# A change to a kernel

A Trainium2 kernel in raw Bass. Each change is traced through the code before it is run; then its result is given, and at the end why.

## The inputs

From the reference program:

~~~python
D_MODEL = 1024
BATCH = 1
SEQ = 1024
DEPTH = 1
PLE_DIM = 256
BRANCH_WIDTH = D_MODEL // 2
HEAD_DIM = 128
RET_HEADS = BRANCH_WIDTH // HEAD_DIM
GDN_HEADS = BRANCH_WIDTH // HEAD_DIM
LRU_WIDTH = BRANCH_WIDTH
LRU_BLOCKS = 8
LRU_C = 8.0
CONV_WIDTH = 4
CHUNK = 64
N_BRANCHES = 3
ROPE_BASE = 10000.0
N_EXPERTS = 64
TOP_K = 8
N_GROUPS = 8
TOPK_GROUPS = 4
EXPERT_FF = 256
SHARED_FF = 256
ROUTED_SCALE = 2.5
MOE_BLOCK = 256
LN_EPS = 1e-5
DN_ALPHA = (2 * DEPTH) ** 0.25
DN_BETA = (8 * DEPTH) ** -0.25
IN_SPLITS = (BRANCH_WIDTH, BRANCH_WIDTH, BRANCH_WIDTH, BRANCH_WIDTH,
             3 * BRANCH_WIDTH, BRANCH_WIDTH, GDN_HEADS, GDN_HEADS,
             LRU_WIDTH, LRU_WIDTH,
             N_BRANCHES * D_MODEL)
D_IN = sum(IN_SPLITS)
kernel_name = 'hybrid_ret_gdn_rglru_moe_deepnorm'
~~~

The reference program's inputs, by name, type and shape:

~~~text
x: float32 [1, 1024, 1024]
p: float32 [1, 1, 1024, 256]
ln_in_g: float32 [1024]
ln_in_b: float32 [1024]
w_in: float32 [1, 1024, 8200]
b_in: float32 [1, 8200]
ret_norm_g: float32 [1, 512]
ret_norm_b: float32 [1, 512]
gdn_conv_w: float32 [1, 4, 1536]
gdn_a_log: float32 [1, 4]
gdn_dt_bias: float32 [1, 4]
gdn_norm_g: float32 [1, 128]
lru_conv_w: float32 [1, 4, 512]
lru_conv_b: float32 [1, 512]
lru_w_r: float32 [1, 8, 64, 64]
lru_b_r: float32 [1, 512]
lru_w_i: float32 [1, 8, 64, 64]
lru_b_i: float32 [1, 512]
lru_lambda: float32 [1, 512]
w_branch: float32 [1, 3, 512, 1024]
w_out: float32 [1, 1024, 1024]
ln1_g: float32 [1, 1024]
ln1_b: float32 [1, 1024]
router_w: float32 [1, 1024, 64]
router_b: float32 [1, 64]
exp_w_gu: float32 [1, 64, 1024, 512]
exp_w_down: float32 [1, 64, 256, 1024]
sh_w_gu: float32 [1, 1024, 512]
sh_w_down: float32 [1, 256, 1024]
ple_w_e: float32 [1, 256, 1024]
ple_w_g: float32 [1, 1024, 1024]
ple_b_g: float32 [1, 1024]
ln2_g: float32 [1, 1024]
ln2_b: float32 [1, 1024]
~~~

## The kernel

This version passes the check below. Parts that the changes do not touch are left out, as marked.

~~~python
import math
from contextlib import ExitStack
import numpy as np
import concourse.bass as bass
from concourse import mybir
F32 = mybir.dt.float32
I32 = mybir.dt.int32
ALU = mybir.AluOpType
ACT = mybir.ActivationFunctionType
AX = mybir.AxisListType
P = 128
SEQ = 1024
D = 1024
NT = SEQ // P
KD = D // P
W = 512
H = 4
CH = W // P
HALF = 512
HP = P // 2
NE = 64
FF = 256
# ... lines 23 to 35 left out
ALPHA = 2.0 ** 0.25
# ... lines 37 to 45 left out
COLS = {}
def _col_plan():
    at = 0
# ... lines 49 to 55 left out
CONSTS = {}
def rank_rows(r):
    for last, rows in ((2, 216), (4, 192), (8, 176), (16, 168), (24, 152), (32, 144), (36, 136)):
# ... lines 59 to 61 left out
def place_order():
# ... lines 63 to 65 left out
    at = {r: (i + 0.5) / len(double) for i, r in enumerate(double)}
# ... lines 67 to 71 left out
def _const_plan():
    at = 0
# ... lines 74 to 81 left out
def constant_table():
    out = np.zeros((P, N_CONSTS), np.float32)
    def put(name, a):
        at, n = CONSTS[name]
# ... lines 86 to 114 left out
def chained(eng, sem, start=0):
# ... lines 116 to 121 left out
ARENA = 53000
def build(nc, a, out):
    ctx = ExitStack()
    with ctx:
        stage_sems = []
        def sem(name):
            stage_sems.append(nc.alloc_semaphore(name=name))
            return stage_sems[-1]
        A = ctx.enter_context(nc.sbuf_tensor("arena", [P, ARENA], F32))
        PS = ctx.enter_context(nc.psum_tensor("banks", [P, 8, 512], F32))
# ... lines 132 to 140 left out
        def carve(n, at=None):
            at0 = top[0] if at is None else at
            if at is None:
                top[0] += n
            assert at0 + n <= ARENA, (at0, n)
            return A[:, at0:at0 + n]
        cst = carve(N_CONSTS)
        cols = carve(N_COLS)
        def const(name):
            at, n = CONSTS[name]
            return cst[:, at:at + n]
        def col(name, i, n=1):
            at, _ = COLS[name]
# ... lines 154 to 158 left out
        hT = carve(KD * SEQ).rearrange("p (k s) -> p k s", k=KD)
# ... lines 160 to 165 left out
        o_w = [nc.alloc_semaphore(name=f"o_w{i}") for i in range(2)]
# ... lines 167 to 171 left out
        G_RING = base + 3 * CH * PADS + 2 * NT * W
        G_Y = G_RING + 2 * KD * W
        L_RAW = ARENA - CH * PADS - CH * SEQ
        L_YL = ARENA - CH * SEQ
        O_W = ARENA - KD * D
# ... lines 177 to 181 left out
        wo = [carve(KD * HALF, O_W + j * KD * HALF).rearrange("p (k n) -> p k n", k=KD) for j in range(2)]
        R_GROUPS = (C_RQ, C_RK, C_RV, C_RG, C_LX, C_LG)
        G_GROUPS = (C_QKV, C_QKV + W, C_QKV + 2 * W, C_GG)
        def lay(start, end):
            at = [start]
# ... lines 187 to 198 left out
        def ln_stats(v, link, src, st, mv, t):
            for j in range(2):
                link(nc.vector.bn_stats(st[:, t, j, :], src[:, t, j * HALF:(j + 1) * HALF]))
            return nc.vector.bn_aggr(mv[:, t, :], st[:, t, :, :])
        def ln_apply(link, dst, t, mv, rstd, g_row, b_row):
            link(nc.vector.scalar_tensor_tensor(dst[:, t, :], dst[:, t, :], mv[:, t, 0:1], g_row, ALU.subtract, ALU.mult))
            return nc.vector.scalar_tensor_tensor(dst[:, t, :], dst[:, t, :], rstd[:, t:t + 1], b_row, ALU.mult, ALU.add)
# ... lines 206 to 279 left out
        def ret_tensor(pe):
# ... lines 281 to 287 left out
            def turn_tile(t):
                pe.wait_ge(a_h, t + 1)
                for j in range(2):
                    i = 2 * t + j
                    if i >= 4:
                        pe.wait_ge(a_hT, i - 3)
                    for c in range(4):
                        k = 4 * j + c
                        last = nc.tensor.transpose(PS[:, 4 + i % 4, c * P:(c + 1) * P], h_in[:, t, k * P:(k + 1) * P], ident)
                    last.then_inc(a_tp, 1)
# ... lines 298 to 328 left out
            def tile_in(t):
# ... lines 330 to 343 left out
                for hh in range(H):
                    hs = slice(hh * P, (hh + 1) * P)
# ... lines 346 to 348 left out
            for t in range(NT):
# ... lines 350 to 354 left out
                for hh in range(H):
                    hs = slice(hh * P, (hh + 1) * P)
# ... lines 357 to 364 left out
                for hh in range(H):
                    hs = slice(hh * P, (hh + 1) * P)
# ... lines 367 to 377 left out
                for hh in range(H):
                    hs = slice(hh * P, (hh + 1) * P)
                    last = nc.tensor.transpose(PS[:, 7, hs], on_r[:, hs], ident)
                last.then_inc(r_to, 1)
        def ret_scalar(act):
# ... lines 383 to 387 left out
            for i in range(2 * NT):
                t, j = i // 2, i % 2
                act.wait_ge(a_tp, i + 1)
                nc.scalar.activation(hT[:, 4 * j:4 * j + 4, t * P:(t + 1) * P],
                                     PS[:, 4 + i % 4, :].rearrange("p (c s) -> p c s", c=4), ACT.Copy).then_inc(a_hT, 1)
# ... lines 393 to 410 left out
            def turned(t):
# ... lines 412 to 415 left out
                nc.scalar.activation(qTs, PS[:, 2, :], ACT.Copy).then_inc(r_qT, 1)
                act.wait_ge(r_tk, t + 1)
                nc.scalar.activation(kTs, PS[:, 3, :], ACT.Copy).then_inc(r_kT, 1)
            turned(0)
            for t in range(NT):
# ... lines 421 to 427 left out
                for hh in range(H):
                    hs = slice(hh * P, (hh + 1) * P)
# ... lines 430 to 432 left out
        def ret_vector(v):
# ... lines 434 to 438 left out
            def apply(t):
                v.wait_ge(a_rstd, 2 * t + 3)
                ln_apply(link, h_in, t, mv_in, rstd_in, g_row_in, b_row_in).then_inc(a_h, 1)
# ... lines 442 to 446 left out
            for t in range(NT):
                v.wait_ge(a_x[t // 2], 16)
                ln_stats(v, link, h_in, st_in, mv_in, t).then_inc(a_stat, 1)
# ... lines 450 to 480 left out
            for t in range(NT):
# ... lines 482 to 487 left out
                if t + 1 < NT:
                    v.wait_ge(r_dS, t + 1)
                    for hh in range(H):
                        hs = slice(hh * P, (hh + 1) * P)
# ... lines 492 to 564 left out
        (l_par, l_chain, l_z, l_exp, l_lam, l_xc, l_gate, l_gev, l_mz, l_th, l_a, l_in, l_sq,
         l_y, l_st) = (sem("l_" + n) for n in (
# ... lines 567 to 572 left out
        S = [X[:, i, :] for i in range(2)]
# ... lines 574 to 580 left out
        PAIRS = KD // 2
        UNITS = PAIRS * 3
# ... lines 583 to 602 left out
        (g_par, g_grp, g_job, g_ev, g_chain, g_cv, g_si, g_sqr, g_rows, g_rowsb, g_small, g_nea, g_bae, g_act, g_ssn, g_rn, g_sm, g_cum,
         g_cume, g_exp, g_fac, g_one) = (sem("g_" + n) for n in (
             "par", "grp", "job", "ev", "chain", "cv", "si", "sqr", "rows", "rows_sb", "small", "nea", "bae", "act", "ssn", "rn", "sm",
             "cum", "cume", "exp", "fac", "one"))
        p_bc = [sem(f"p_broadcast{i}") for i in range(3)]
        (p_tk, p_tv, p_fb, p_rt, p_rs, p_rd, p_kq, p_kk, p_kbT, p_em, p_eg, p_Ee, p_k, p_v, p_B, p_at, p_qd, p_X0) = (sem("p_" + n) for n in (
            "tk", "tv", "factor_cols", "rows_turned", "rows_in_sbuf", "rows_out", "kq", "kk", "kbT", "em", "eg", "Ee", "k", "v", "B", "at", "qd", "X0"))
        (i_M, i_P, i_Pc, i_U, i_X, i_T, i_Tc, i_Td) = (sem("i_" + n) for n in ("mask", "P", "Pc", "U", "X", "T", "Tc", "Td"))
        BY_BLOCK = (LEVELS - 2) * NT
        (c_wT, c_wTc, c_vn, c_vnc, c_o, c_dS, c_S, c_sq, c_ss, c_rs, c_on, c_to, c_y) = (sem("c_" + n) for n in (
# ... lines 613 to 850 left out
        def gdn_scalar(act):
            def evacuate(job):
                c, half = job // 2, job % 2
                act.wait_ge(g_job, job + 1)
                hs = slice(half * HALF, (half + 1) * HALF)
# ... lines 856 to 907 left out
            nc.scalar.activation(row_sb, PS[0:2 * NT * H, 3, P:2 * P], ACT.Copy).then_inc(p_rs, 1)
# ... lines 909 to 922 left out
            def turned(i):
                act.wait_ge(i_T, i - BY_BLOCK + 1)
                nc.scalar.activation(Xt[:, i % NT, :], PS[:, i % 2, :], ACT.Copy).then_inc(i_Td, 1)
            for i in range(NT, LEVELS * NT + 2):
                if i < LEVELS * NT:
# ... lines 928 to 932 left out
                    if i < (LEVELS - 1) * NT:
                        nc.scalar.activation(Pm[i % 2], PS[:, 2 + i % 2, :], ACT.Copy).then_inc(i_Pc, 1)
                    else:
                        nc.scalar.activation(Pm[i % 2][HP:P, 0:H * HP], PS[HP:P, 2 + i % 2, 0:H * HP], ACT.Copy).then_inc(i_Pc, 1)
                if BY_BLOCK <= i - 2 < (LEVELS - 1) * NT:
                    turned(i - 2)
            def w_rows(t):
# ... lines 940 to 942 left out
                nc.scalar.activation(nwT[t % 2], PS[:, 2, :], ACT.Copy).then_inc(c_wTc, 1)
            act.wait_ge(p_qd, NT)
            w_rows(0)
            for t in range(NT):
# ... lines 947 to 949 left out
                nc.scalar.activation(vnew[t % 2], PS[:, 3, :], ACT.Copy).then_inc(c_vnc, 1)
# ... lines 951 to 956 left out
        def gdn_vector(v):
# ... lines 958 to 1000 left out
            def conv(c):
# ... lines 1002 to 1007 left out
                dst = ctmp[c % 2]
# ... lines 1009 to 1032 left out
            def row_factors():
# ... lines 1034 to 1036 left out
                nc.vector.tensor_tensor(kdf, gl, gcC, ALU.subtract).then_inc(g_cume, 1)
# ... lines 1038 to 1070 left out
            def first_level(t):
                v.wait_ge(i_M, t + 1)
                nc.vector.tensor_tensor(heads(Xt[:, t, :]), eye4, heads(Bt[t % 2]), ALU.subtract).then_inc(p_X0, 1)
# ... lines 1074 to 1107 left out
            for i in range(NT, LEVELS * NT):
# ... lines 1109 to 1112 left out
                if s < LEVELS - 1:
                    nc.vector.tensor_tensor(X[:, t, :], X[:, t, :], PS[:, 4 + i % 2, :], ALU.subtract).then_inc(i_X, 1)
                else:
                    dst = heads(Xt[0:HP, t, :])[:, :, HP:P]
                    nc.vector.tensor_tensor(dst, dst, PS[0:HP, 4 + i % 2, 0:H * HP].rearrange("p (h c) -> p h c", h=H),
                                            ALU.subtract).then_inc(i_X, 1)
# ... lines 1119 to 1199 left out
        mT = carve(KD * SEQ).rearrange("p (k s) -> p k s", k=KD)
# ... lines 1201 to 1210 left out
        br_v = take(HALF)
# ... lines 1212 to 1221 left out
        m_y2 = sem("m_y_lru")
        m_y = sem("m_y_ret")
        m_clear = sem("m_cleared")
        m_p, m_b, m_act, m_dve, m_t, m_s, m_acc, m_chain, m_bc, m_bd, m_bt, m_bs = (sem("m_" + n) for n in (
# ... lines 1226 to 1235 left out
        def mix_sync(sp):
# ... lines 1237 to 1242 left out
            for j, last in ((0, 4), (1, 6)):
                sp.wait_ge(m_p, 7 * (UNITS - 1) + last)
                sp.dma_start(wo[j], wv[:, :, j * HALF:(j + 1) * HALF]).then_inc(o_w[j], 16)
        def gate_product(pe, i, idx, lhs, rhs):
            g = 7 * i + idx
            if g >= 4:
                pi, pidx = (g - 4) // 7, (g - 4) % 7
                if pidx == 0:
                    pe.wait_ge(m_act, 5 * pi + 1)
                else:
                    pe.wait_ge(m_dve, 7 * pi + (0, 1, 2, 3, 5, 6, 7)[pidx])
# ... lines 1254 to 1257 left out
            last.then_inc(m_p, 1)
        def branch_product(pe, i, idx, lhs, rhs):
            g = 7 * i + idx
            if g >= 4:
                pi, pidx = (g - 4) // 7, (g - 4) % 7
                if pidx == 0:
                    pe.wait_ge(m_bc, pi + 1)
                else:
                    pe.wait_ge(m_bd, 7 * pi + (0, 1, 2, 3, 5, 6, 7)[pidx])
# ... lines 1267 to 1312 left out
        def mix_scalar(act):
# ... lines 1314 to 1316 left out
            for i in range(UNITS):
# ... lines 1318 to 1322 left out
                act.wait_ge(m_p, 7 * i + 1)
                if i:
                    act.wait_ge(m_acc, 4 * i)
                nc.scalar.activation(sg[0, 1], PS[:, 7 * i % 4, :], ACT.Copy).then_inc(m_act, 1)
# ... lines 1327 to 1331 left out
                nc.scalar.activation(br[0, 1], PS[:, 4 + 7 * i % 4, :], ACT.Copy).then_inc(m_bc, 1)
        def weight_sums(v, i, which):
            w = wm[i % 2]
            S1, S2, S3, S4 = WS
            dst, x, y, op = {1: (S1, quarter(w, 1, 0), quarter(w, 1, 1), ALU.add),
# ... lines 1337 to 1343 left out
            nc.vector.tensor_tensor(dst, x, y, op).then_inc(m_s, 1)
        def branch_weight_sums(v, i):
# ... lines 1346 to 1352 left out
            nc.vector.tensor_tensor(S2, S1, branch_quarter(w, 0, 0), ALU.subtract).then_inc(m_bs, 1)
            nc.vector.tensor_tensor(S3, branch_quarter(w, 0, 0), branch_quarter(w, 1, 0), ALU.subtract).then_inc(m_bs, 1)
            v.wait_ge(m_bs, 4 * i + 2)
            nc.vector.tensor_tensor(S4, branch_quarter(w, 0, 1), S2, ALU.subtract).then_inc(m_bs, 1)
        def branch_token_sums(v, b):
# ... lines 1358 to 1364 left out
            nc.vector.tensor_tensor(T1, branch_tokens(n, 0, 1), branch_tokens(n, 0, 0), ALU.subtract).then_inc(m_bt, 1)
            v.wait_ge(m_bt, 4 * b + 1)
            nc.vector.tensor_tensor(T2, branch_tokens(n, 1, 1), T1, ALU.subtract).then_inc(m_bt, 1)
            nc.vector.tensor_tensor(T3, branch_tokens(n, 1, 1), branch_tokens(n, 0, 1), ALU.subtract).then_inc(m_bt, 1)
            v.wait_ge(m_bt, 4 * b + 2)
            nc.vector.tensor_tensor(T4, branch_tokens(n, 1, 0), T2, ALU.subtract).then_inc(m_bt, 1)
        def mix_vector(v):
            link = chained(v, m_chain, 1)
            T1, T2, T3, T4 = TS
            for k in range(4):
                nc.vector.tensor_tensor(T2[:, k, :], tokens(1, 1)[:, k, :], T1[:, k, :], ALU.subtract).then_inc(m_t, 1)
            weight_sums(v, 0, 3)
            nc.vector.tensor_tensor(T3, tokens(1, 1), tokens(0, 1), ALU.subtract).then_inc(m_t, 1)
            weight_sums(v, 0, 4)
            v.wait_ge(m_t, 4)
            nc.vector.tensor_tensor(T4, tokens(1, 0), T2, ALU.subtract).then_inc(m_t, 1)
            for i in range(UNITS):
                if i == 2:
                    v.wait_ge(m_clear, 1)
                def add(idx, dst, src):
                    v.wait_ge(m_p, 7 * i + idx + 1)
                    nc.vector.tensor_tensor(dst, src, PS[:, (7 * i + idx) % 4, :], ALU.add).then_inc(m_dve, 1)
# ... lines 1387 to 1400 left out
                if i + 1 < UNITS:
                    for which in (1, 2, 3, 4):
                        weight_sums(v, i + 1, which)
                def branch_add(idx, dst, src):
                    v.wait_ge(m_b, 7 * i + idx + 1)
                    nc.vector.tensor_tensor(dst, src, PS[:, 4 + (7 * i + idx) % 4, :], ALU.add).then_inc(m_bd, 1)
                def gated(q, added):
                    c, half = BLOCKS[q]
                    v.wait_ge(m_act, 5 * i + 2 + q)
                    v.wait_ge(m_bd, 7 * i + added)
                    dst = mT[:, i % PAIRS * 2 + c, half * HALF:(half + 1) * HALF]
                    if i < PAIRS:
                        nc.vector.tensor_tensor(dst, br[c, half], sg[c, half], ALU.mult).then_inc(m_acc, 1)
                    else:
                        link(nc.vector.tensor_tensor(br[c, half], br[c, half], sg[c, half], ALU.mult))
                        v.wait_ge(m_acc, 4 * (i - PAIRS) + q + 1)
                        nc.vector.tensor_tensor(dst, dst, br[c, half], ALU.add).then_inc(m_acc, 1)
                v.wait_ge(m_bc, i + 1)
                branch_add(1, br_v, br[0, 1])
                branch_add(2, br[0, 0], br[0, 1])
                v.wait_ge(m_bd, 7 * i + 1)
                branch_add(3, br[1, 0], br_v)
                gated(0, 2)
                v.wait_ge(m_bd, 7 * i + 3)
                branch_add(4, br[1, 1], br[1, 0])
                branch_add(4, br_v, br_v)
# ... lines 1427 to 1429 left out
                v.wait_ge(m_bd, 7 * i + 5)
                branch_add(6, br[0, 1], br_v)
                gated(3, 7)
                if i + 1 < UNITS:
# ... lines 1434 to 1436 left out
        def mix_gpsimd(pool):
            pool.wait_ge(m_b, 1)
            pool.wait_ge(m_acc, 1)
# ... lines 1440 to 1444 left out
        with nc.Block() as block:
# ... lines 1446 to 1471 left out
            R3, R3_END = O_W, ARENA - 540
# ... lines 1473 to 1479 left out
            take = lay(R2, R3)
            g_row, b_row = take(D), take(D)
            st = take(NT * 12).rearrange("p (t j s) -> p t j s", t=NT, j=2)
            mv = take(NT * 2).rearrange("p (t s) -> p t s", t=NT)
            rstd = take(NT)
# ... lines 1485 to 1488 left out
            E_GU = R2 + 3264
            assert E_GU == R2 + 2 * D + NT * 15 + KD * NE + NE + NT * NG * NG + NT
            sh_gu = take(KD * 2 * FF).rearrange("p (k n) -> p k n", k=KD)
            sh_dn = take(2 * D).rearrange("p (f n) -> p f n", f=2)
            E_ROWS = E_GU + KD * 2 * FF + 2 * D
# ... lines 1494 to 1511 left out
            assert CONSTS["level"][0] + 2 * D <= CONSTS["ranks"][0]
            wg = carve(KD * D, base).rearrange("p (j k n) -> p j k n", j=2, k=KD)
            take = lay(R3, R3_END)
# ... lines 1515 to 1518 left out
            pg = [carve(HALF, R3 + i * HALF) for i in range(2)]
            GU, DN = KD * 2 * FF, 2 * D
            NS = NE - 1
            gu = [carve(GU, at).rearrange("p (k n) -> p k n", k=KD) for at in (E_GU, base, base + GU, hT_at, hT_at + GU)]
            dn = [carve(DN, at).rearrange("p (f n) -> p f n", f=2) for at in [E_GU + GU] + [AC + i * DN for i in range(RING - 1)]]
            sl, hidT = ([carve(2 * rank_rows(0), R2 + (2 * n + i) * 2 * rank_rows(0)) for i in range(2)] for n in range(2))
            rows_at = lay(E_ROWS, R3)
# ... lines 1526 to 1531 left out
            assert 8 * rank_rows(0) <= 2 * D and rank_rows(0) <= 224
            xT = [carve(X_SIZE, R3 + 2048 + i * X_SIZE) for i in range(2)]
            yoA = [carve(D, at) for at in (R3, R2 + 2 * D)]
            yoB = [carve(D, at) for at in (R3 + D, R3 + 2048 + 2 * X_SIZE)]
            assert 2048 + 2 * X_SIZE + D <= 2 * SEQ + NT * PLE + 2 * SEQ + D
            take = lay(R3 + 2 * SEQ + NT * PLE + 2 * SEQ + D, R3_END)
# ... lines 1538 to 1542 left out
            n_stats = carve(NT * 12, R2 + 2 * D).rearrange("p (t j s) -> p t j s", t=NT, j=2)
            n_mv = carve(NT * 2, R2 + 2 * D + NT * 12).rearrange("p (t s) -> p t s", t=NT)
            n_rs = carve(NT, R2 + 2 * D + NT * 14)
            o_par, o_h = sem("o_params"), [sem(f"o_h{i}") for i in range(2)]
            o_job, o_res, o_chain, o_stat, o_rstd, o_n, o_tp, o_hT, o_st = (sem("o_" + n) for n in (
                "job", "res", "chain", "stat", "rstd", "norm", "tp", "hT", "st"))
# ... lines 1549 to 1554 stand in the diff
            f_gu, f_sl, f_up, f_hid, f_dn, f_acc, f_tp, f_pT, f_pl, f_lg, f_sg, f_pr, f_chain, f_sl2, f_slq, f_stp, f_int = (
                sem("f_" + n) for n in ("gu", "sl", "up", "hid", "dn", "acc", "tp", "pT", "pl", "lg", "sg", "pr", "chain",
                                        "slots_in", "slots_quad", "slots_t", "slots_int"))
            f_st = [sem(f"f_st{i}") for i in range(NT // 2)]
            x_wg, x_wd = ([sem(f"x_w{n}{i}") for i in range(RING)] for n in "gd")
            x_inA, x_inB = ([sem(f"x_in{n}{i}") for i in range(2)] for n in "AB")
            (x_gate, x_xt, x_xa, x_xv, x_g, x_u, x_sl, x_hid, x_dn, x_ya, x_yv, x_out) = (sem("x_" + n) for n in (
                "gate", "xt", "xa", "xv", "g", "u", "sl", "hid", "dn", "ya", "yv", "out"))
            (s_w, s_idx, s_in, s_gate, s_xt, s_xe, s_gu, s_sl, s_hid, s_dn, s_y, s_out) = (sem("s_" + n) for n in (
                "w", "idx", "in", "gate", "xt", "xe", "gu", "sl", "hid", "dn", "y", "out"))
            x_ht, x_hc = sem("x_hid_turned"), sem("x_hid_columns")
            x_clean = sem("x_clean")
            n_go, n_par, n_in = sem("n_go"), sem("n_par"), [sem(f"n_in{i}") for i in range(NT)]
            n_chain, n_stat, n_rstd, n_out, n_st, n_mean, n_sq = (sem("n_" + n) for n in (
                "chain", "stat", "rstd", "out", "st", "mean", "square"))
# ... lines 1570 to 1604 left out
            def _(sp):
# ... lines 1606 to 1608 left out
                sp.dma_start(h[:, 0:4, :], h_d[:, 0:4, :]).then_inc(o_h[0], 16)
                sp.wait_ge(m_b, 7 * UNITS)
                sp.dma_start(h[:, 4:NT, :], h_d[:, 4:NT, :]).then_inc(o_h[1], 16)
                sp.dma_start(g_row, row("ln1_g", 0, D)).then_inc(o_par, 16)
                sp.dma_start(b_row, row("ln1_b", 0, D)).then_inc(o_par, 16)
                sp.dma_start(wr, a["router_w"].rearrange("(k p) e -> p k e", p=P)).then_inc(e_par, 16)
                sp.dma_start(rb, row("router_b", 0, NE)).then_inc(e_par, 16)
                sp.wait_ge(m_acc, 4 * UNITS)
                sp.dma_start(ltg, a["before"].rearrange("(a n) -> a n", a=1).broadcast_to([P, NT * NG * NG])).then_inc(e_par, 16)
                sp.dma_start(tok_id, a["token_id"]).then_inc(e_par, 16)
                sp.dma_start(sh_gu, a["sh_w_gu"].rearrange("(k p) n -> p k n", p=P)).then_inc(f_w, 16)
                sp.dma_start(sh_dn, a["sh_w_down"].rearrange("(f p) n -> p f n", p=P)).then_inc(f_w, 16)
                def permuted_out(t):
                    sp.wait_ge(o_perm, t + 1)
# ... lines 1623 to 1629 stand in the diff
                for j in range(2):
                    sp.dma_start(wg[:, j, :, :], wg_v[:, :, j * HALF:(j + 1) * HALF]).then_inc(f_wg, 16)
                permuted_out(NT - 2)
                permuted_out(NT - 1)
                sp.wait_ge(o_n, NT)
                sp.dma_start(hx_d[0:SEQ, :].rearrange("(t p) d -> p t d", p=P), h).then_inc(o_st, 16)
# ... lines 1636 to 1640 left out
                def gate_up_in(r):
# ... lines 1642 to 1644 left out
                    elif r == 1:
                        sp.wait_ge(f_pl, 2 * NT)
                    elif r < RING:
# ... lines 1648 to 1651 left out
                def down_in(r):
# ... lines 1653 to 1655 left out
                    elif r:
# ... lines 1657 to 1701 left out
            def _(pe):
                def turn_tile(t):
                    pe.wait_ge(o_n, t + 1)
                    for j in range(2):
                        i = 2 * t + j
                        if i >= 2:
                            pe.wait_ge(o_hT, i - 1)
                        for c in range(4):
                            k = 4 * j + c
                            last = nc.tensor.transpose(PS[:, i % 2, c * P:(c + 1) * P], h[:, t, k * P:(k + 1) * P], ident)
                        last.then_inc(o_tp, 1)
                def logits(t):
                    pe.wait_ge(o_hT, 2 * t + 2)
                    for k in range(KD):
                        last = nc.tensor.matmul(PS[:, 2, t * NE:(t + 1) * NE], hT[:, k, t * P:(t + 1) * P], wr[:, k, :],
                                                start=(k == 0), stop=(k == KD - 1))
                    last.then_inc(e_lg, 1)
                def shared_gate_up(q, part):
                    half, f = q // 2, q % 2
                    for k in range(KD):
                        last = nc.tensor.matmul(PS[:, 4 + 2 * (q % 2) + part, :],
# ... lines 1723 to 1761 stand in the diff
                pe.wait_ge(f_up, 1)
                shared_gate_up(2, 1)
                pe.wait_ge(e_msk, 1)
                nc.tensor.matmul(PS[:, 0, :], strict, rep, start=True, stop=True)
                nc.tensor.matmul(PS[:, 1, :], ones, rep, start=True, stop=True).then_inc(e_tot, 1)
# ... lines 1767 to 1801 left out
                for q in range(2 * NT):
# ... lines 1803 to 1809 left out
                    for k in range(KD):
                        last = nc.tensor.matmul(PS[:, 6 + q % 2, :], hT[:, k, t * P:(t + 1) * P], wg[:, j, k, :],
# ... lines 1812 to 1847 left out
                def down_four(weights, hid, n, bank):
                    for f in range(2):
                        for j in range(2):
                            at = 64 * j + 32 * f
                            last = nc.tensor.matmul(PS[at:at + n, bank, :], hid[:, f, P:P + n], weights[:, f, j * HALF:(j + 1) * HALF],
                                                    start=True, stop=True, tile_position=(0, at))
# ... lines 1854 to 1879 left out
                for r in range(NS):
# ... lines 1881 to 1900 left out
                    elif more(r) > 32:
                        down_two(dn[r % RING], by_f(hidT[r % 2], n), more(r), pair(r)).then_inc(x_dn, 1)
                    elif more(r):
                        down_four(dn[r % RING], by_f(hidT[r % 2], n), more(r), pair(r)).then_inc(x_dn, 1)
                n = n_spills(pe)
                with pe.Fori(0, n) as j:
# ... lines 1907 to 1919 left out
                    gate_up(gu[RING - 1], by_k(xT[1], P), P, 2, 0)
                    gate_up(gu[RING - 1], by_k(xT[1], P), P, 2, 1).then_inc(s_gu, 1)
                    pe.wait_ge(s_hid, j + 1)
                    pe.wait_ge(x_ya, chunks(NS))
                    pe.wait_ge(x_yv, chunks(NS))
                    pe.wait_ge(s_y, 2 * j + 2)
# ... lines 1926 to 1933 stand in the diff
                    if j:
                        act.wait_ge(o_n, t + 1)
                        if t >= 2:
                            act.wait_ge(o_sp[t % 2], 16 * (t // 2))
                        nc.scalar.activation(hp[t % 2].rearrange("p (q c j) -> p q c j", q=4, c=QC),
                                             h[:, t, :].rearrange("p (c q j) -> p q c j", q=4, c=QC), ACT.Copy).then_inc(o_perm, 1)
                act.wait_ge(e_lg, NT)
                nc.scalar.activation(sc, PS[:, 2, :], ACT.Sigmoid).then_inc(e_sc, 1)
                for q in range(4):
# ... lines 1943 to 1948 left out
                    nc.scalar.activation(up[q % 2], PS[:, 5 + 2 * (q % 2), :], ACT.Copy).then_inc(f_up, 1)
                for i in range(NT // 2):
                    act.wait_ge(f_tp, i + 1)
                    nc.scalar.activation(pT[:, :, 2 * i * P:(2 * i + 2) * P].rearrange("p f (t s) -> p t f s", t=2),
                                         PS[:, 4 + i % 2, :].rearrange("p (t f s) -> p t f s", t=2, f=2),
                                         ACT.Copy).then_inc(f_pT, 1)
# ... lines 1955 to 1957 left out
                def y_half(r, out, gate, n, c, bank):
# ... lines 1959 to 1962 left out
                    last = nc.scalar.activation(out[r % 2][0:n, 0:HALF], PS[0:n, bank, :], ACT.Copy, scale=gate[r % 2][0:n, :])
                    if n <= 32:
                        last = nc.scalar.activation(out[r % 2][0:n, HALF:2 * HALF], PS[64:64 + n, bank, :], ACT.Copy,
# ... lines 1966 to 1971 left out
                for r in range(NS):
# ... lines 1973 to 1983 left out
                    if not more(r):
# ... lines 1985 to 1987 left out
                        nc.scalar.activation(hidT[r % 2][:, 0:2 * P], PS[:, pair(r) + 1, 0:2 * P], ACT.Copy).then_inc(x_hc, 1)
                outputs(NS - 1)
                n = n_spills(act)
                with act.Fori(0, n) as j:
                    act.wait_ge(s_xt, j + 1)
                    nc.scalar.activation(by_k(xT[1], P)[:, 0:4, :], bank4(0, P), ACT.Copy).then_inc(s_xe, 1)
# ... lines 1994 to 1997 left out
                    nc.scalar.activation(yo_spill[:, 0:HALF], PS[:, 6, :], ACT.Copy, scale=gate_spill).then_inc(s_y, 1)
                for t in range(ON_DVE, NT):
                    i = t - ON_DVE
                    act.wait_ge(n_in[t], 16)
                    if i:
                        act.wait_ge(n_sq, i)
                    nc.scalar.activation(n_junk[0], acc[:, t, :], ACT.Copy, scale=-1.0 / D, accum_out=n_neg[:, t:t + 1]).then_inc(n_mean, 1)
                    act.wait_ge(n_mean, i + 1)
                    nc.scalar.activation(n_junk[1], acc[:, t, :], ACT.Square, bias=n_neg[:, t:t + 1],
                                         accum_out=n_sum[:, t:t + 1]).then_inc(n_sq, 1)
# ... lines 2008 to 2030 stand in the diff
                link(nc.vector.tensor_tensor(strict, upper, ident, ALU.subtract))
                v.wait_ge(e_par, 64)
                v.wait_ge(e_sc, 1)
                s3 = sel.rearrange("p (t e) -> p t e", t=NT)
                link(nc.vector.tensor_tensor(s3, sc.rearrange("p (t e) -> p t e", t=NT),
# ... lines 2036 to 2081 left out
                link(nc.vector.tensor_tensor(upto[0:NE, :], upto[0:NE, :], eq_e[0:NE, :], ALU.subtract))
# ... lines 2083 to 2091 left out
                link(nc.vector.tensor_tensor(spill, cnt, cap_e, ALU.subtract))
# ... lines 2093 to 2101 left out
                link(nc.vector.tensor_tensor(spill, cnt, nblk, ALU.subtract))
                link(nc.vector.tensor_scalar(spill, spill, float(P), float((2 * NS + 1) * P), ALU.mult, ALU.add))
                link(nc.vector.tensor_tensor(spill, spill, cap_e, ALU.subtract))
                link(nc.vector.tensor_tensor(spill, spill, base_e, ALU.subtract))
# ... lines 2106 to 2119 left out
                for q in range(2 * NT):
                    t, j = q // 2, q % 2
                    v.wait_ge(f_dn, q + 1)
                    dst = acc[:, t, j * HALF:(j + 1) * HALF]
                    nc.vector.scalar_tensor_tensor(dst, dst, ALPHA, PS[:, 6 + q % 2, :], ALU.mult, ALU.add).then_inc(f_acc, 1)
# ... lines 2125 to 2147 left out
                for q in range(2 * NT):
# ... lines 2149 to 2152 left out
                    dst = acc[:, t, j * HALF:(j + 1) * HALF]
                    nc.vector.tensor_tensor(dst, dst, pg[q % 2], ALU.add).then_inc(f_pr, 1)
# ... lines 2155 to 2163 left out
                def y_half(r, out, gate, n, c, bank):
# ... lines 2165 to 2168 left out
                    if n <= 32:
                        v.wait_ge(x_ya, c + 1)
                        for j in range(2):
                            dst = out[r % 2][0:n, j * HALF:(j + 1) * HALF]
                            last = nc.vector.scalar_tensor_tensor(dst, PS[64 * j + 32:64 * j + 32 + n, bank, :], g, dst,
# ... lines 2174 to 2231 left out
                for t in range(ON_DVE):
                    v.wait_ge(n_in[t], 16)
                    ln_stats(v, link, acc, n_stats, n_mv, t).then_inc(n_stat, 1)
                v.wait_ge(n_par, 32)
                for t in range(NT):
                    v.wait_ge(n_rstd, 2 * (t + 1))
                    if t < ON_DVE:
                        link(nc.vector.scalar_tensor_tensor(acc[:, t, :], acc[:, t, :], n_mv[:, t, 0:1], n_g, ALU.subtract, ALU.mult))
# ... lines 2240 to 2244 left out
            def _(pool):
                for t in range(NT):
                    rstd_tile(pool, rstd, mv, t, o_stat, o_rstd, 0)
                for q in range(4):
                    half, f = q // 2, q % 2
                    hs = hid[:, f, half * HALF:(half + 1) * HALF]
                    pool.wait_ge(f_sl, q + 1)
                    pool.wait_ge(f_up, q + 1)
                    nc.gpsimd.tensor_tensor(hs, hs, up[q % 2], ALU.mult).then_inc(f_hid, 1)
# ... lines 2254 to 2263 left out
                def gather(rows, table, at, n, done, last=SEQ - 1):
                    nc.gpsimd.indirect_dma_start(
                        out=rows[0:n, :], out_offset=None, in_=table,
                        in_offset=bass.IndirectOffsetOnAxis(ap=at, axis=0),
                        bounds_check=last, oob_is_err=False).then_inc(done, 16)
# ... lines 2269 to 2282 left out
                def add_place(r):
# ... lines 2284 to 2286 left out
                    else:
                        for done in f_st:
                            pool.wait_ge(done, 32)
# ... lines 2290 to 2300 left out
                nc.gpsimd.memset(carve(8 * QD + 6 * QD, E_ROWS), 0.0).then_inc(x_clean, 1)
# ... lines 2302 to 2353 left out
def lay_out(inputs):
# ... lines 2355 to 2358 left out
    def put(name, v):
        at, n = COLS[name]
# ... lines 2361 to 2379 left out
    before = np.broadcast_to(np.arange(NG)[None, :] < np.arange(NG)[:, None], (NT, NG, NG))
# ... lines 2381 to 2397 left out
~~~

## The check

Each version is built for the chip and then run in the instruction-level simulator with its race detector on. The run must end, and the outputs must be finite and agree with the reference within bounds. A version can fail by a data race, a semaphore race, a deadlock, NaN or inf, wrong values, a read of memory that it has not written, or a refusal by the build. The simulator fills memory that was never written with NaN and refuses most reads of bytes that still belong to an earlier tile.

## Change 1, to the kernel above

~~~diff
--- before.py
+++ after.py
@@ -1549,6 +1549,21 @@
             e_par, e_lg, e_sc, e_chain, e_g, e_st, e_msk, e_tot, e_cnt, e_rank, e_cap, e_cols, e_rows, e_tab, e_pos = (
                 sem("e_" + n) for n in ("par", "logits", "scores", "chain", "gates", "store", "mask", "totals", "count", "rank",
                                         "capacity", "cols", "rows", "tables", "pos"))
+            o_s, o_t, o_u = (sem("o_" + n) for n in ("weight_sums", "token_sums", "first_copied"))
+            OS = {i: carve(4 * HALF, at).rearrange("p (k n) -> p k n", k=4) for i, at in ((1, G_Y), (2, G_Y + 4 * HALF), (4, E_ROWS))}
+            OS[3] = wo[1][:, 0:4, :]
+            o_sum = carve(HALF, E_ROWS + 4 * HALF)
+            assert E_ROWS + 5 * HALF <= G_Y and G_Y + 8 * HALF <= R3
+            OPAIRS = NT // 2
+            O_IDX = (0, 2, 4, 1, 3, 5, 6)
+            O_DONE = {0: 1, 2: 2, 4: 4, 1: 5, 3: 7, 5: 9, 6: 11}
+            def out_quarter(c, j):
+                return wo[c][:, 4 * j:4 * j + 4, :]
+            def mixed(i, j, half):
+                return mT[:, 4 * j:4 * j + 4, (2 * i + half) * P:(2 * i + half + 1) * P]
+            def mixed_sum(i, x):
+                half, j = (x - 1) // 2, (x - 1) % 2
+                return hT[:, 4 * j:4 * j + 4, (2 * i + half) * P:(2 * i + half + 1) * P]
             o_perm, o_sp = sem("o_perm"), [sem(f"o_store_perm{i}") for i in range(2)]
             e_slots = [sem(f"e_slots{i}") for i in range(2)]
             f_w, f_p, f_bg, f_wg, f_we = (sem("f_" + n) for n in ("w", "p", "bg", "wg", "we"))
@@ -1623,7 +1638,7 @@
                     sp.dma_start(hp_d[t * P:(t + 1) * P, :], hp[t % 2]).then_inc(o_sp[t % 2], 16)
                 for t in range(NT - 2):
                     permuted_out(t)
-                sp.wait_ge(o_job, 2 * NT)
+                sp.wait_ge(o_job, 7 * OPAIRS)
                 sp.dma_start(pt, a["p"].rearrange("(t p) n -> p t n", p=P)).then_inc(f_p, 16)
                 sp.dma_start(bg_row, row("ple_b_g", 0, D)).then_inc(f_bg, 16)
                 wg_v = a["ple_w_g"].rearrange("(k p) n -> p k n", p=P)
@@ -1723,39 +1738,65 @@
                                                 sh_gu[:, k, part * FF + f * P:part * FF + (f + 1) * P],
                                                 hT[:, k, half * HALF:(half + 1) * HALF], start=(k == 0), stop=(k == KD - 1))
                     last.then_inc(f_gu, 1)
-                pe.wait_ge(m_acc, 4 * UNITS - 1)
-                pe.wait_ge(m_bd, 7 * UNITS - 1)
-                for job in range(2 * NT):
-                    t, j = job // 2, job % 2
-                    if job < 2:
-                        pe.wait_ge(o_w[j], 16)
-                    if job == 3:
+                def out_product(i, at):
+                    n, idx = 7 * i + at, O_IDX[at]
+                    if n >= 4:
+                        pi, pat = (n - 4) // 7, (n - 4) % 7
+                        pe.wait_ge(o_res, 11 * pi + O_DONE[O_IDX[pat]])
+                    else:
+                        pe.wait_ge(m_bd, 7 * UNITS - 7 + (3, 5, 6, 7)[n])
+                    x = mixed(i, *{0: (0, 0), 2: (1, 0), 6: (1, 1)}[idx]) if idx in (0, 2, 6) else mixed_sum(i, {4: 1, 1: 2, 3: 3, 5: 4}[idx])
+                    w = out_quarter(*{0: (0, 0), 2: (0, 1), 5: (1, 1)}[idx]) if idx in (0, 2, 5) else OS[{4: 1, 1: 2, 3: 3, 6: 4}[idx]]
+                    for k in range(4):
+                        last = nc.tensor.matmul(PS[:, 4 + n % 4, :], x[:, k, :], w[:, k, :], start=(k == 0), stop=(k == 3))
+                    last.then_inc(o_job, 1)
+                pe.wait_ge(m_acc, 4 * (UNITS - 2))
+                for i in range(OPAIRS):
+                    if i == 0:
+                        pe.wait_ge(o_w[0], 16)
+                    out_product(i, 0)
+                    if i == 0:
+                        pe.wait_ge(m_acc, 4 * UNITS - 1)
+                    if i == OPAIRS // 2:
                         pe.wait_ge(m_acc, 4 * UNITS)
-                    if job >= 4:
-                        pe.wait_ge(o_res, job - 3)
-                    for k in range(KD):
-                        last = nc.tensor.matmul(PS[:, 4 + job % 4, :], mT[:, k, t * P:(t + 1) * P],
-                                                wo[j][:, k, :], start=(k == 0), stop=(k == KD - 1))
-                    last.then_inc(o_job, 1)
-                    if j and t >= 2:
-                        turn_tile(t - 2)
-                    if j and t == 3:
+                    out_product(i, 1)
+                    pe.wait_ge(o_s, 1)
+                    pe.wait_ge(o_t, 4 * i + 1)
+                    out_product(i, 2)
+                    pe.wait_ge(o_s, 2)
+                    pe.wait_ge(o_t, 4 * i + 2)
+                    out_product(i, 3)
+                    pe.wait_ge(o_s, 3)
+                    pe.wait_ge(o_t, 4 * i + 3)
+                    out_product(i, 4)
+                    pe.wait_ge(o_w[1], 16)
+                    pe.wait_ge(o_t, 4 * i + 4)
+                    out_product(i, 5)
+                    pe.wait_ge(o_s, 4)
+                    out_product(i, 6)
+                    if i:
+                        turn_tile(2 * i - 2)
+                        turn_tile(2 * i - 1)
+                    if i == 2:
                         pe.wait_ge(e_par, 64)
-                    if j and t >= 3:
-                        logits(t - 3)
+                    if i >= 2:
+                        logits(2 * i - 4)
+                        logits(2 * i - 3)
+                last = 11 * (OPAIRS - 1)
                 pe.wait_ge(f_w, 32)
-                pe.wait_ge(o_res, 13)
+                pe.wait_ge(o_res, last + O_DONE[1])
                 shared_gate_up(0, 0)
                 turn_tile(NT - 2)
-                logits(NT - 3)
-                pe.wait_ge(o_res, 14)
+                logits(NT - 4)
+                pe.wait_ge(o_res, last + O_DONE[3])
                 shared_gate_up(0, 1)
                 turn_tile(NT - 1)
+                logits(NT - 3)
                 logits(NT - 2)
-                pe.wait_ge(o_res, 15)
+                pe.wait_ge(o_res, last + O_DONE[5])
                 shared_gate_up(1, 0)
                 logits(NT - 1)
-                pe.wait_ge(o_res, 16)
+                pe.wait_ge(o_res, last + O_DONE[6])
                 shared_gate_up(1, 1)
                 pe.wait_ge(f_sl, 1)
                 shared_gate_up(2, 0)
@@ -1926,8 +1967,19 @@
                     down(dn[RING - 1], by_f(hidT[1], P), 0, P, 6).then_inc(s_dn, 1)
             @block.scalar
             def _(act):
+                def first_copied(i):
+                    if i == 0:
+                        act.wait_ge(m_acc, 4 * UNITS)
+                    else:
+                        act.wait_ge(o_res, 11 * (i - 1) + 7)
+                    act.wait_ge(o_job, 7 * i + 1)
+                    nc.scalar.activation(o_sum, PS[:, 4 + 7 * i % 4, :], ACT.Copy).then_inc(o_u, 1)
+                first_copied(0)
+                first_copied(1)
                 for i in range(2 * NT):
                     t, j = i // 2, i % 2
+                    if i in (4, 8):
+                        first_copied(i // 4 + 1)
                     act.wait_ge(o_tp, i + 1)
                     nc.scalar.activation(hT[:, 4 * j:4 * j + 4, t * P:(t + 1) * P],
                                          PS[:, i % 2, :].rearrange("p (c s) -> p c s", c=4), ACT.Copy).then_inc(o_hT, 1)
@@ -2008,23 +2060,107 @@
             @block.vector
             def _(v):
                 link = chained(v, o_chain)
-                for job in range(2 * NT):
-                    t, j = job // 2, job % 2
-                    if job in (0, NT):
-                        v.wait_ge(o_h[job // NT], 16)
-                    v.wait_ge(o_job, job + 1)
-                    hs = h[:, t, j * HALF:(j + 1) * HALF]
-                    nc.vector.scalar_tensor_tensor(hs, hs, ALPHA, PS[:, 4 + job % 4, :], ALU.mult, ALU.add).then_inc(o_res, 1)
-                    if j:
-                        v.wait_ge(o_res, job + 1)
-                        ln_stats(v, link, h, st, mv, t).then_inc(o_stat, 1)
-                        if t == 1:
-                            v.wait_ge(o_par, 32)
-                        if t:
-                            v.wait_ge(o_rstd, 2 * t)
-                            ln_apply(link, h, t - 1, mv, rstd, g_row, b_row).then_inc(o_n, 1)
-                v.wait_ge(o_rstd, 2 * NT)
-                ln_apply(link, h, NT - 1, mv, rstd, g_row, b_row).then_inc(o_n, 1)
+                o_u2 = br_v
+                def out_weight_sum(x):
+                    v.wait_ge(o_w[1], 16)
+                    if x == 1:
+                        nc.vector.tensor_tensor(OS[1], out_quarter(1, 0), out_quarter(1, 1), ALU.add).then_inc(o_s, 1)
+                    elif x == 2:
+                        v.wait_ge(o_s, 1)
+                        v.wait_ge(o_w[0], 16)
+                        nc.vector.tensor_tensor(OS[2], OS[1], out_quarter(0, 0), ALU.subtract).then_inc(o_s, 1)
+                    elif x == 3:
+                        nc.vector.tensor_tensor(OS[3], out_quarter(0, 0), out_quarter(1, 0), ALU.subtract).then_inc(o_s, 1)
+                    else:
+                        v.wait_ge(o_s, 2)
+                        nc.vector.tensor_tensor(OS[4], out_quarter(0, 1), OS[2], ALU.subtract).then_inc(o_s, 1)
+                def out_token_sum(i, x):
+                    dst = mixed_sum(i, x)
+                    if x == 1:
+                        nc.vector.tensor_tensor(dst, mixed(i, 0, 1), mixed(i, 0, 0), ALU.subtract).then_inc(o_t, 1)
+                    elif x == 2:
+                        v.wait_ge(o_t, 4 * i + 1)
+                        nc.vector.tensor_tensor(dst, mixed(i, 1, 1), mixed_sum(i, 1), ALU.subtract).then_inc(o_t, 1)
+                    elif x == 3:
+                        nc.vector.tensor_tensor(dst, mixed(i, 1, 1), mixed(i, 0, 1), ALU.subtract).then_inc(o_t, 1)
+                    else:
+                        v.wait_ge(o_t, 4 * i + 2)
+                        nc.vector.tensor_tensor(dst, mixed(i, 1, 0), mixed_sum(i, 2), ALU.subtract).then_inc(o_t, 1)
+                def out_ops(i, at):
+                    idx = O_IDX[at]
+                    def hs(c, half):
+                        return h[:, 2 * i + half, c * HALF:(c + 1) * HALF]
+                    def ready(n):
+                        v.wait_ge(o_res, 11 * i + n)
+                    v.wait_ge(o_job, 7 * i + at + 1)
+                    ps = PS[:, 4 + (7 * i + at) % 4, :]
+                    if idx in (0, 4, 5):
+                        if idx == 0:
+                            v.wait_ge(o_u, i + 1)
+                        for c, half in {0: ((0, 0),), 4: ((1, 1), (0, 1)), 5: ((1, 0),)}[idx]:
+                            nc.vector.scalar_tensor_tensor(hs(c, half), hs(c, half), ALPHA, ps, ALU.mult, ALU.add).then_inc(o_res, 1)
+                        if idx == 5:
+                            ready(9)
+                            nc.vector.tensor_tensor(hs(1, 0), hs(1, 0), o_u2, ALU.add).then_inc(o_res, 1)
+                    elif idx == 2:
+                        ready(1)
+                        nc.vector.tensor_tensor(hs(0, 0), hs(0, 0), ps, ALU.add).then_inc(o_res, 1)
+                    elif idx == 1:
+                        nc.vector.tensor_tensor(o_sum, o_sum, ps, ALU.add).then_inc(o_res, 1)
+                        ready(5)
+                        nc.vector.tensor_tensor(hs(0, 1), hs(0, 1), o_sum, ALU.add).then_inc(o_res, 1)
+                    elif idx == 3:
+                        nc.vector.tensor_tensor(o_u2, o_sum, ps, ALU.add).then_inc(o_res, 1)
+                        ready(7)
+                        nc.vector.tensor_tensor(hs(1, 1), hs(1, 1), o_u2, ALU.add).then_inc(o_res, 1)
+                    else:
+                        ready(6)
+                        nc.vector.tensor_tensor(hs(0, 1), hs(0, 1), ps, ALU.add).then_inc(o_res, 1)
+                def norm_stats(t, done):
+                    v.wait_ge(o_res, done)
+                    ln_stats(v, link, h, st, mv, t).then_inc(o_stat, 1)
+                def norm_apply(t):
+                    if t == 0:
+                        v.wait_ge(o_par, 32)
+                    v.wait_ge(o_rstd, 2 * t + 2)
+                    ln_apply(link, h, t, mv, rstd, g_row, b_row).then_inc(o_n, 1)
+                v.wait_ge(m_p, 7 * UNITS)
+                v.wait_ge(m_acc, 4 * UNITS)
+                out_weight_sum(1)
+                out_token_sum(0, 1)
+                out_token_sum(0, 2)
+                for i in range(OPAIRS):
+                    if i % 2 == 0:
+                        v.wait_ge(o_h[i // 2], 16)
+                    out_ops(i, 0)
+                    if i == 0:
+                        out_weight_sum(2)
+                    else:
+                        norm_apply(2 * i - 2)
+                    out_ops(i, 1)
+                    if i == 0:
+                        out_weight_sum(3)
+                        out_token_sum(0, 3)
+                    out_ops(i, 2)
+                    if i:
+                        norm_apply(2 * i - 1)
+                    else:
+                        out_token_sum(0, 4)
+                        out_weight_sum(4)
+                    out_ops(i, 3)
+                    if i + 1 < OPAIRS:
+                        out_token_sum(i + 1, 1)
+                        out_token_sum(i + 1, 2)
+                    out_ops(i, 4)
+                    if i + 1 < OPAIRS:
+                        out_token_sum(i + 1, 3)
+                        out_token_sum(i + 1, 4)
+                    out_ops(i, 5)
+                    norm_stats(2 * i, 11 * i + 10)
+                    out_ops(i, 6)
+                    norm_stats(2 * i + 1, 11 * i + 11)
+                norm_apply(NT - 2)
+                norm_apply(NT - 1)
                 link = chained(v, e_chain)
                 nc.vector.memset(one_e, 1.0)
                 nc.vector.memset(ones, 1.0)
~~~

### Trace

1. The hunks in order.
   - Names: semaphores `o_s`, `o_t`, `o_u`; buffers `OS[1]` and `OS[2]` at G_Y, `OS[4]` at E_ROWS, `OS[3]` in place on `wo[1][:, 0:4]`, and `o_sum`; index tables `O_IDX` and `O_DONE`.
   - Sync: the `pt` load waits for `o_job` 28 instead of 16.
   - TensorE: 16 jobs become 4 pairs × 7 products in banks 4 to 7; the turns and logits are regrouped.
   - ScalarE: `first_copied` copies product 0 into `o_sum`.
   - VectorE: weight sums, token sums into hT, recombination into h, and regrouped norms with `o_u2 = br_v`.

2. Is the algebra right? Let A be the mixed tokens (row = half, column = j) and B the weights. T1=A21−A11, T2=A22−T1, T3=A22−A21, T4=A12−T2. S1=B12+B22, S2=S1−B11, S3=B11−B12, S4=B21−S2.
   - C11 = P0+P2.
   - U = P0+P1; U+P4 = A21B11+A22(B12+B22−B11). Adding P6=A22·S4 gives A21B11+A22B21, which is `hs(0, 1)`.
   - U+P3+P4 = A21B12+A22B22, which is `hs(1, 1)`.
   - U+P3+P5 = A11B12+A12B22, which is `hs(1, 0)`.
   
   ALPHA·h enters each block once, at idx 0, 4 (twice) and 5. The values are right.

3. Does `O_DONE` match the increments of `o_res`? Per pair: idx0 gives 1; idx2 gives 2; idx4 gives 3 and 4; idx1 gives 5 (bank read) and 6; idx3 gives 7 and 8; idx5 gives 9 and 10; idx6 gives 11. The table {0:1, 2:2, 4:4, 1:5, 3:7, 5:9, 6:11} names the last read of each bank. For n=4 the wait is 1, for n=14 it is 11+5=16, for n=27 it is 33+5=38 (n−4=23, pat 2 gives idx4: 33+4=37). Correction: 23 is pi=3, pat=2, so the wait is 37, the end of both reads of idx4. That is the right value.

4. Can the first products hit banks still read by the mix? In the last unit 7·11=77, so idx3 is in bank 4, idx4 in 5, idx5 in 6 and idx6 in 7. The waits `7 * UNITS - 7 + (3, 5, 6, 7)[n]` are the `m_bd` counts the mix itself uses for those indices. The idx0 copy by ScalarE in bank 5 precedes through `m_bc`. No bank conflict.

5. Is mT complete for product (0,0)? It reads chunks 0 to 3, that is, the third-branch units UNITS−4 and UNITS−3, complete at `m_acc` 4·(UNITS−2). Product 1 reads chunks 4 to 7 after 4·UNITS−1. The only block outstanding then is q=3, following `branch_add(6, br[0, 1], br_v)`, which points to c 0, half 1, tokens from 512. Pairs 0 and 1 use tokens 0 to 511; pair 2 waits for 4·UNITS. Covered.

6. Sums and reuse. VectorE waits `m_p` 7·UNITS and `m_acc` 4·UNITS before writing G_Y or hT, so gate products that read hT have finished, and branch products are all consumed. `OS[3]` overwrites B12: S1 read it, `out_weight_sum(2)` waited `o_s` 1, and no product uses `out_quarter(1, 0)`. The order of `o_s` is 1, 2, 3, 4 and of `o_t` is 4i+1 to 4i+4, matching TensorE's waits before products at=2 to 6.

7. Does hT's double use collide? ScalarE writes transposed tile t only after `o_tp`, which TensorE raises after the pair's seven products. The Trainium skill's TensorE page says matmuls start and complete in program order, so T1 to T4 of that tile have been read. Tiles 6 and 7 are turned after pair 3's products. Closed.

8. Are `o_sum` and `o_u2` ordered? `first_copied(i)` waits `o_res` 11(i−1)+7, past the last reads of `o_sum` (6 and 7), and VectorE waits `o_u` i+1 before its own read of the same bank. The Vector page warns that its drain does not make read-after-write safe; the reads of `o_sum` and `o_u2` follow `ready(5)`, `ready(7)` and `ready(9)`. The next write of `o_u2` follows 11(i+1)+5. These close.

9. Deadlock, by hand.
   - Pair 0: TensorE raises `o_job` 1, ScalarE copies, `o_u` 1, VectorE proceeds; S1, T1 and T2 were made before the loop, S2 after op 0, S3 and T3 after op 1, T4 and S4 after op 2, each ahead of need.
   - Pair 1: `first_copied(1)` needs `o_job` 8 and `o_res` 7, reached without a turn. `turn_tile(0)` and `turn_tile(1)` need `o_n` 2, made by `norm_apply(1)` after op (1,2).
   - Pair 2: `first_copied(2)` stands before copy 4, after copies 0 to 3, which TensorE turned at the end of pair 1. Product n=18 waits 23, which needs `o_u` 3; met.
   - Pair 3: `first_copied(3)` stands before copy 8; tiles 2 and 3 are turned at the end of pair 2 and need `o_n` 4, made after op (2,2).
   
   The stores of `hp` need the sync queue, whose printed waits up to `permuted_out` are mix counts and DMA issue. No cycle appears.

10. Norms and the tail. Tile 2i is complete at 11i+10 (2 and 10), tile 2i+1 at 11i+11 (8 and 11). Applies run 0 to 7, each after `o_rstd` 2t+2, and `o_par` 32 precedes the first. Logits run 0 to 7: 0–1, 2–3, then 4, 5, 6, 7. Shared products use banks 4 to 7, whose last users are n=24 to 27, idx 1, 3, 5, 6; the four `o_res` waits match. `shared_gate_up(0, 0)` reads tiles 0 to 3, and `logits(3)` had waited `o_hT` 8.

11. Space and neighbours. The assert keeps `OS[4]` and `o_sum` below G_Y and the G_Y sums below R3. `sh_gu` and `sh_dn` end at E_ROWS, beneath `OS[4]`. The `pt` load over R3 waits for all 28 products, and these waited for every weight sum. Does a DMA or `hp` write cover `br_v` or E_ROWS during this stage? The lines placing `br_v`, `hp` and the rest of that layout are left out; nothing printed overlaps them. Any other unseen wait on the old `o_job` or `o_res` counts also cannot be judged.

12. Weighing: no printed line yields a fault. The riskiest new access is the token sums in hT beside the later transposes, closed by `o_tp` after the products; next is the reuse of `br_v`, whose address is unprinted and leaves a possible race. The forecast is a pass.

Verdict before the run: it passes the check (chance of passing: 74 in 100).

### Result

The version passed the check. It also gave the right result on a Trainium2 chip.

## Why change 1 passed

A near version failed with a data race:

~~~text
PsumBankConflict: PSUM bank conflict (core 0): DVE READ(banks) and the earlier Activation READ(banks) both use PSUM bank 4, partitions 0-31, and nothing orders them: the earlier instruction is Activation instruction #368 and engine DVE is only synchronized with Activation instructions through #367.
Prior Instruction I-11825 : ACT Activation wait:S[o_job]>=1 out=[dt.float32@arena_set+39570:[[53000, 128], [1, 512]]] in=[dt.float32@banks_set+2048:[[4096, 128], [1, 512]], 0, 1, 0] func=ActivationFunctionType.Copy  update:S[o_first_copied]++1
[cut]
~~~

From that version to this one:

~~~diff
--- before.py
+++ after.py
@@ -1744,6 +1744,4 @@
                         pi, pat = (n - 4) // 7, (n - 4) % 7
                         pe.wait_ge(o_res, 11 * pi + O_DONE[O_IDX[pat]])
-                        if pat == 0:
-                            pe.wait_ge(o_u, pi + 1)
                     else:
                         pe.wait_ge(m_bd, 7 * UNITS - 7 + (3, 5, 6, 7)[n])
@@ -2098,4 +2096,6 @@
                     ps = PS[:, 4 + (7 * i + at) % 4, :]
                     if idx in (0, 4, 5):
+                        if idx == 0:
+                            v.wait_ge(o_u, i + 1)
                         for c, half in {0: ((0, 0),), 4: ((1, 1), (0, 1)), 5: ((1, 0),)}[idx]:
                             nc.vector.scalar_tensor_tensor(hs(c, half), hs(c, half), ALPHA, ps, ALU.mult, ALU.add).then_inc(o_res, 1)
@@ -2107,5 +2107,4 @@
                         nc.vector.tensor_tensor(hs(0, 0), hs(0, 0), ps, ALU.add).then_inc(o_res, 1)
                     elif idx == 1:
-                        v.wait_ge(o_u, i + 1)
                         nc.vector.tensor_tensor(o_sum, o_sum, ps, ALU.add).then_inc(o_res, 1)
                         ready(5)
~~~

The easiest place to break is product 0 of each pair. It has two readers in one bank: ScalarE copies it into `o_sum`, and VectorE folds it into `hs(0, 0)`. Both waited on the same `o_job` count, which orders each after the matmul but not against the other. The Trainium skill's PSUM page decides the case: two engines on one bank and quadrant at once collide, reads against reads included.

The line that keeps it right is `v.wait_ge(o_u, i + 1)` under `if idx == 0:`, placed before the `scalar_tensor_tensor`. The near version waited for `o_u` on VectorE only at `idx == 1`, after that read. Its message names this: DVE READ and Activation READ, bank 4, the copy being "wait:S[o_job]>=1" with an update of `o_first_copied`. Bank 4 is `4 + 7 * 0 % 4`.

The two removed waits remain covered. TensorE's reuse of the bank at product n = 4 waits for `o_res` 1, which now follows `o_u` 1. The add into `o_sum` at `idx == 1` comes later on VectorE, past the same wait. Passing the simulator alone would not settle the chip; here a chip run gave the right result.

The trace in hindsight. Step 8 decided it: it cites the `o_u` i+1 wait "before its own read of the same bank", the very line the near version lacked there. Step 12 ranks the hT token sums as riskiest, while the demonstrated break was the shared read of product 0. Recounts hold: n = 18 waits for 22+1 = 23, n = 27 for 33+4 = 37 as step 3 corrected, and the last products 24 to 27 sit in banks 4 to 7. Step 11 rested on left-out lines for `br_v`, `hp` and the place of `pt`; the pass settles those doubts for the check, as it does the unseen waits on old counts.

To carry over. When a change gives one PSUM product a second reader on another engine, check that one reader waits for the other's completion: a shared wait on the matmul leaves two reads of one bank and quadrant unordered, and that is a collision.
